# A change to a kernel

A Trainium2 kernel in Tile. Each change is traced through the code before it is run; then its result is given, and at the end why.

## The inputs

From the reference program:

~~~python
D_MODEL = 1024
BATCH = 1
SEQ = 512
DEPTH = 2
N_A_LAYERS = max(1, DEPTH // 2)
N_B_LAYERS = DEPTH - N_A_LAYERS
SSM_GROUP = 16
SSM_GROUPS = D_MODEL // SSM_GROUP
SSM_STATE = 64
STEP_MIN = 1e-3
STEP_MAX = 1e-1
N_HEADS = 16
QK_NOPE_DIM = 64
QK_ROPE_DIM = 32
QK_DIM = QK_NOPE_DIM + QK_ROPE_DIM
V_DIM = 64
Q_LORA_RANK = 384
KV_LORA_RANK = 256
ROPE_THETA = 10000.0
Q_BLOCK = 128
D_FF = -(-8 * D_MODEL // (3 * 256)) * 256
EPS = 1e-6
NEG_INF = -1e30
kernel_name = 'yoco_s5_mla_hybrid'
~~~

The reference program's inputs, by name, type and shape:

~~~text
x: float32 [1, 512, 1024]
positions: int32 [1, 512]
mix_norm: float32 [2, 1024]
ffn_norm: float32 [2, 1024]
ffn_w_gate_up: float32 [2, 1024, 5632]
ffn_w_down: float32 [2, 2816, 1024]
ssm_w_in: float32 [1, 1024, 1024]
ssm_lambda_re: float32 [1, 64, 64]
ssm_lambda_im: float32 [1, 64, 64]
ssm_log_step: float32 [1, 64]
ssm_b_re: float32 [1, 64, 64, 16]
ssm_b_im: float32 [1, 64, 64, 16]
ssm_c_re: float32 [1, 64, 16, 64]
ssm_c_im: float32 [1, 64, 16, 64]
ssm_d: float32 [1, 1024]
ssm_w_glu: float32 [1, 1024, 2048]
kv_in_norm: float32 [1024]
mla_w_kv_a: float32 [1024, 288]
mla_kv_a_norm: float32 [256]
mla_w_kv_b: float32 [256, 2048]
mla_k_nope_norm: float32 [64]
mla_k_rope_norm: float32 [32]
mla_w_q_a: float32 [1, 1024, 384]
mla_q_a_norm: float32 [1, 384]
mla_w_q_b: float32 [1, 384, 1536]
mla_q_nope_norm: float32 [1, 64]
mla_q_rope_norm: float32 [1, 32]
mla_w_o: float32 [1, 1024, 1024]
~~~

## The kernel

This version passes the check below. Parts that the changes do not touch are left out, as marked.

~~~python
from contextlib import ExitStack
import numpy as np
import concourse.bass as bass
from concourse import mybir
F32 = mybir.dt.float32
F32R = mybir.dt.float32r
BF16 = mybir.dt.bfloat16
I32 = mybir.dt.int32
AF = mybir.ActivationFunctionType
ALU = mybir.AluOpType
AX = mybir.AxisListType
PSUM = bass.MemoryType.PSUM
P = 128
D = 1024
S = 512
KD = D // P
DFF = 2816
KF = DFF // P
T = 4
C = S // T
NPAIR = 32
NCT = 8
PPC = NPAIR // NCT
# ... lines 24 to 27 left out
MAGIC = 12582912.0
# ... lines 29 to 33 left out
INV1 = _round12(1.0 / (2.0 * np.pi))
INV2 = _round12(1.0 / (2.0 * np.pi) - INV1)
INV3 = float(np.float32(1.0 / (2.0 * np.pi) - INV1 - INV2))
LN2H = _round12(np.log(2.0))
LN2L = float(np.float32(np.log(2.0) - LN2H))
TWO_PI_DOWN = float(np.nextafter(np.float32(2.0 * np.pi), np.float32(0.0)))
TWO_PI_SAFE = TWO_PI_DOWN * (1.0 - 2.0 ** -22)
def const_table():
# ... lines 42 to 48 stand in the diff
            cols["rep"][r, i, i * 32 + r] = 1.0
    cols["rep"] = cols["rep"].reshape(P, T * P)
    cols["g2mask"] = np.stack([((p // 16) % 2) == g2 for g2 in range(2)], axis=1)
    cols["kdelta"] = (p[:, None] % 16) == np.arange(16)[None, :]
    cols["causal"] = np.where(np.arange(P)[None, :] <= p[:, None], 0.0, -1e30)
    inv = np.float32(10000.0) ** (-np.arange(0, 32, 2, dtype=np.float32) / np.float32(32))
    cols["invfreq"] = np.broadcast_to(inv, (P, 16))
    cols["ones"] = np.ones((P, P))
# ... lines 57 to 61 left out
    return np.concatenate(parts, axis=1), off
_CONST, _COFF = const_table()
class Trunk:
    def __init__(self, ctx, tc, a):
        self.ctx, self.tc, self.nc, self.a = ctx, tc, tc.nc, a
        nc = self.nc
        self.const = ctx.enter_context(tc.tile_pool(name="const", bufs=1))
        self.wp = ctx.enter_context(tc.tile_pool(name="wp", bufs=1))
# ... lines 70 to 75 stand in the diff
        nc.vector.memset(self.halfpi, float(np.pi / 2))
    def c(self, n):
        lo, hi = _COFF[n]
        return self.ct[:, lo:hi]
    def s(self, n):
        lo, hi = self.soff[n]
        return self.sm[:, lo:hi]
    def banks(self, st, **tags):
        self.psp = st.enter_context(self.tc.tile_pool(name="psp", bufs=1, space=PSUM))
        self.nb = tags
    def ps(self, tag="ps"):
        return self.psp.tile([P, 512], F32, name="ps_" + tag, tag=tag, bufs=self.nb[tag])
    def weights(self, src, shape, gain=None):
        nc = self.nc
        cols = int(np.prod(shape))
        w = self.wp.tile([P, 1152], F32, name="w", bufs=4)[:, :cols]
# ... lines 92 to 107 stand in the diff
            kw = {n: d for n, d in zip(names, shape)}
            wh, wl = wh.rearrange(pat, **kw), wl.rearrange(pat, **kw)
        return wh, wl
    def mm3(self, out, lhs, rhs, start, stop):
        nc = self.nc
        (lh, ll), (rh, rl) = lhs, rhs
        nc.tensor.matmul(out=out, lhsT=lh, rhs=rh, start=start, stop=False)
        nc.tensor.matmul(out=out, lhsT=lh, rhs=rl, start=False, stop=False)
        nc.tensor.matmul(out=out, lhsT=ll, rhs=rh, start=False, stop=stop)
    def split(self, hi, lo, src, gain=None):
        nc = self.nc
        if gain is None:
            nc.scalar.activation(out=hi, in_=src, func=AF.Copy)
            nc.vector.tensor_tensor(out=lo, in0=src, in1=hi.bitcast(F32), op=ALU.subtract)
        else:
            nc.scalar.activation(out=hi, in_=src, func=AF.Copy, scale=gain)
            nc.vector.scalar_tensor_tensor(out=lo, in0=src, scalar=gain, in1=hi.bitcast(F32), op0=ALU.mult, op1=ALU.subtract)
    def rsqrt(self, pool, out, src, scale, tag):
        v = self.nc.vector
        shp = list(out.shape)
        x = pool.tile(shp, F32, name=tag + "x")
        t = pool.tile(shp, F32, name=tag + "t")
        y = pool.tile(shp, I32, name=tag + "y")
        v.tensor_scalar(out=x, in0=src, scalar1=scale, scalar2=EPS, op0=ALU.mult, op1=ALU.add)
        v.tensor_scalar(out=y, in0=x.bitcast(I32), scalar1=-0.5, scalar2=1597463007.0, op0=ALU.mult, op1=ALU.add)
        y = y.bitcast(F32)
        for k in range(3):
            v.tensor_tensor(out=t, in0=y, in1=x, op=ALU.mult)
            v.scalar_tensor_tensor(out=t, in0=t, scalar=-0.5, in1=y, op0=ALU.mult, op1=ALU.mult)
            v.scalar_tensor_tensor(out=out if k == 2 else y, in0=t, scalar=1.5, in1=y, op0=ALU.add, op1=ALU.mult)
    def round_off(self, out, src, scale=1.0):
        v = self.nc.vector
        v.tensor_scalar(out=out, in0=src, scalar1=scale, scalar2=MAGIC, op0=ALU.mult, op1=ALU.add)
        v.tensor_scalar(out=out, in0=out, scalar1=-MAGIC, scalar2=None, op0=ALU.add)
# ... lines 142 to 182 left out
    def sincos(self, pool, sin, cos, turns, tag):
        nc = self.nc
        t = pool.tile(list(turns.shape), F32, name=tag + "abs", bufs=1)
        nc.scalar.activation(out=sin, in_=turns, func=AF.Sin, scale=TWO_PI_SAFE)
        nc.scalar.activation(out=t, in_=turns, func=AF.Abs)
        nc.scalar.activation(out=cos, in_=t, func=AF.Sin, scale=-TWO_PI_SAFE, bias=self.halfpi)
    def load(self):
        nc, a = self.nc, self.a
        nc.sync.dma_start(out=self.sm, in_=a["smalls"])
        for k in range(KD):
# ... lines 193 to 222 stand in the diff
            eng.tensor_tensor(out=out, in0=x, in1=y, op=op)
        M_, A_, S_ = ALU.mult, ALU.add, ALU.subtract
        lr, li = self.s("lam_re"), self.s("lam_im")
        step, decay, rho = t32("step"), t32("decay"), t32("rho")
        self.exp_exact(sp, step, self.s("log_step"), "e")
# ... lines 228 to 237 left out
        phi = t32("phi")
        tt(phi, F4, s1, A_)
        phh = sp.tile([P, NPAIR], F32R, name="phh")
        phl = t32("phl")
        v.tensor_copy(out=phh, in_=phi)
        phf = phh.bitcast(F32)
        tt(phl, F4, phf, S_)
        tt(phl, phl, s1, A_)
        sn, cs = t32("sn"), t32("cs")
        self.sincos(sp, sn, cs, ph, "b")
# ... lines 248 to 253 stand in the diff
        v.memset(Ai[:, :, 0], 0.0)
        tt(Ar[:, :, 1], decay, cs, M_)
        tt(Ai[:, :, 1], decay, sn, M_)
        m1, m2 = t32("m1"), t32("m2")
        def cmul(orr, oi, ar, ai, br, bi):
            tt(m1, ar, br, M_)
            tt(m2, ai, bi, M_)
            tt(orr, m1, m2, S_)
# ... lines 262 to 288 left out
        NB = 2
        Wbd = [sp.tile([P, PPC, 2, T, 2, 16], F32, name=f"Wbd{i}") for i in range(NB)]
        Obd = [sp.tile([P, PPC, 2, T, 2, 16], F32, name=f"Obd{i}") for i in range(NB)]
        Kp = [sp.tile([P, PPC, 2 * T - 1, 16], F32, name=f"Kp{i}") for i in range(NB)]
        Xr = [sp.tile([P, PPC, C], F32, name=f"Xr{i}") for i in range(NB)]
        Xi = [sp.tile([P, PPC, C], F32, name=f"Xi{i}") for i in range(NB)]
        for b in range(NB):
            g.memset(Wbd[b], 0.0)
            g.memset(Obd[b], 0.0)
# ... lines 298 to 337 stand in the diff
            nc.sync.dma_start(out=bc, in_=a["ssm_bc"][t])
            B0, B1, C0, C1 = (bc[:, :, j, :] for j in range(4))
            def bb(x, n):
# ... lines 341 to 355 stand in the diff
            tt(eb, bb(C1, T + 1), gg(Ai, T + 1), M_, g)
            tt(E[:, :, 0], ea, eb, S_)
            ea2 = cp.tile([P, PPC, T + 1, 16], F32, name="ea", bufs=1)
            eb2 = cp.tile([P, PPC, T + 1, 16], F32, name="eb", bufs=1)
            tt(ea2, bb(C0, T + 1), gg(Ai, T + 1), M_)
            tt(eb2, bb(C1, T + 1), gg(Ar, T + 1), M_, g)
            v.scalar_tensor_tensor(out=E[:, :, 1].rearrange("p a b c -> p a (b c)"), in0=ea2.rearrange("p a b c -> p a (b c)"),
# ... lines 363 to 371 stand in the diff
                                     lhsT=Wbd[b][:, pp, c, T - 1].rearrange("p a b -> p (a b)"),
                                     rhs=E[:, pp, c, 0:T].rearrange("p a b -> p (a b)"), start=c == 0, stop=c == 1)
# ... lines 374 to 380 stand in the diff
                                 start=i == 0, stop=i == T - 1)
            Tb = cp.tile([P, PPC, T, 2, 16], F32, name="Tb")
            for g2 in range(2):
                for hf in range(2):
# ... lines 385 to 476 stand in the diff
        wgu, wd = a[f"w_gu{l}"], a[f"w_down{l}"]
# ... lines 478 to 491 stand in the diff
                for half in range(2):
# ... lines 493 to 499 stand in the diff
                    nc.tensor.matmul(out=sp, lhsT=self.c("ones"), rhs=acc, start=True, stop=True)
                    with tc.tile_pool(name=f"fr{l}", bufs=1) as rp:
                        self.rsqrt(rp, rstd, sp, 1.0 / D, "fr")
                    tp = st.enter_context(tc.tile_pool(name=f"ft{l}", bufs=2))
                gt = tp.tile([P, S], F32, name="gt")
                sg = tp.tile([P, S], F32, name="sg")
                v.tensor_tensor(out=gt, in0=pss[0], in1=rstd, op=ALU.mult)
                nc.scalar.activation(out=sg, in_=gt, func=AF.Silu)
# ... lines 508 to 511 left out
            for m in range(KD):
                ps = self.ps()
                for part, (k0, k1) in enumerate(((0, 8), (8, 16), (16, KF))):
                    w = self.weights(wd[m, :, k0 * P:k1 * P], (k1 - k0, P))
                    for k in range(k0, k1):
                        self.mm3(ps, (w[0][:, k - k0], w[1][:, k - k0]), (ah[k], al[k]), k == 0, k == KF - 1)
                v.tensor_tensor(out=self.x[:, m], in0=self.x[:, m], in1=ps, op=ALU.add)
    def mla(self):
        tc, nc, a = self.tc, self.nc, self.a
        v, g = nc.vector, nc.gpsimd
        M_, A_, S_ = ALU.mult, ALU.add, ALU.subtract
        ident = self.c("ident")
# ... lines 524 to 536 stand in the diff
            v.tensor_copy(out=posf, in_=pos)
            ang = ip.tile([P, 4, 16], F32, name="ang")
            tt(ang, posf.unsqueeze(2).broadcast_to([P, 4, 16]), self.c("invfreq").unsqueeze(1).broadcast_to([P, 4, 16]), M_)
            _, _, ph = self.turns(ip, ang, "a")
            sn = ip.tile([P, 4, 16], F32, name="sn")
            cs = ip.tile([P, 4, 16], F32, name="cs")
            self.sincos(ip, sn, cs, ph, "a")
            tabs = {}
            for w in ("q", "k"):
                gn = self.s(w + "rope")
                for n, tab, half in (("c1", cs, 0), ("s2", sn, 1), ("s1", sn, 0), ("c2", cs, 1)):
                    z = lp.tile([P, 4, 16], F32, name=f"rt{w}{n}")
                    tt(z, tab, gn[:, 16 * half:16 * half + 16].unsqueeze(1).broadcast_to([P, 4, 16]), M_)
                    tabs[w, n] = z
            maskb = lp.tile([P, P], BF16, name="maskb")
# ... lines 552 to 572 stand in the diff
                    ch = lp.tile([P, S], F32R, name=f"{name}h{m}")
# ... lines 574 to 587 stand in the diff
                                     start=True, stop=True)
            rs = lp.tile([P, 4], F32, name="rs")
            self.rsqrt(ip, rs, cps[:, 0:4], 1.0 / D, "r1")
            rs2 = ip.tile([P, 4], F32, name="rs2")
            tt(rs2, rs, rs, M_)
            tf = lp.tile([P, 3, 4], F32, name="tf")
            tfs = lp.tile([P, 3, 4], F32, name="tfs")
            tmp = ip.tile([P, 2, 4], F32, name="tmp")
            for j, dim in enumerate((RKV, RQ)):
                v.scalar_tensor_tensor(out=tmp[:, j], in0=cps[:, 4 + 4 * j:8 + 4 * j], scalar=1.0 / dim, in1=rs2, op0=M_, op1=M_)
            tr = ip.tile([P, 2, 4], F32, name="tr")
            self.rsqrt(ip, tr, tmp, 1.0, "r2")
            tt(tf[:, 0], tr[:, 0], rs, M_)
            tt(tf[:, 1], tr[:, 1], rs, M_)
# ... lines 602 to 608 stand in the diff
            v.tensor_copy(out=kr.rearrange("p a b -> p (a b)"), in_=kps[:, 0:128])
            krs = ip.tile([P, 4, 32], F32, name="krs")
            tt(krs, kr, kr, M_)
            kss = ip.tile([P, 4], F32, name="kss")
            v.reduce_sum(out=kss, in_=krs, axis=AX.X)
            v.scalar_tensor_tensor(out=kss, in0=kss, scalar=1.0 / 32, in1=rs2, op0=M_, op1=M_)
            ksr = ip.tile([P, 4], F32, name="ksr")
            self.rsqrt(ip, ksr, kss, 1.0, "r3")
            tt(ksr, ksr, rs, M_)
            tt(kr, kr, ksr.unsqueeze(2).broadcast_to([P, 4, 32]), M_)
            krot = lp.tile([P, 4, 32], F32, name="krot")
            t1 = ip.tile([P, 4, 16], F32, name="t1")
            t2 = ip.tile([P, 4, 16], F32, name="t2")
            tt(t1, kr[:, :, 0:16], tabs["k", "c1"], M_)
            tt(t2, kr[:, :, 16:32], tabs["k", "s2"], M_)
            tt(krot[:, :, 0:16], t1, t2, S_)
# ... lines 625 to 634 stand in the diff
        ident = self.c("ident")
# ... lines 636 to 645 stand in the diff
            wq = self.weights(a["w_q_b"][qt], (3, 384))
            Kt = qp.tile([P, 4, 4, 96], F32, name="Kt")
            Qt = qp.tile([P, 4, 4, 96], F32, name="Qt")
            Vt = qp.tile([P, 4, 2, 192], F32, name="Vt")
            ss = qp.tile([P, 3, 4, 4], F32, name="ss")
            g.memset(Vt[:, :, :, 64:128], 0.0)
            g.tensor_copy(out=Kt[:, :, :, 64:96], in_=krot.unsqueeze(2).broadcast_to([P, 4, 4, 32]))
            quarters[qt] = (wkv, wq, Kt, Qt, Vt, ss)
        def proj_kv(qt, b):
            wkv, wq, Kt, Qt, Vt, ss = quarters[qt]
            tk = slice(b * P, (b + 1) * P)
            pk = self.ps("a")
            for k, (ch, cl) in enumerate(low["kv"]):
                self.mm3(pk, (ch[:, tk], cl[:, tk]), (wkv[0][:, k], wkv[1][:, k]), k == 0, k == 1)
            pk4 = pk.rearrange("p (a h d) -> p a h d", a=2, h=4)
            nc.scalar.activation(out=Kt[:, b, :, 0:64], in_=pk4[:, 0], func=AF.Copy)
            nc.scalar.activation(out=Vt[:, b].rearrange("p a (c d) -> p a c d", c=3)[:, :, 0::2, :],
                                 in_=pk4[:, 1].rearrange("p (a c) d -> p a c d", a=2), func=AF.Copy, scale=tf[:, 0, b:b + 1])
            sq = qp.tile([P, 4, 64], F32, name="sqk")
            tt(sq, Kt[:, b, :, 0:64], Kt[:, b, :, 0:64], M_, g)
            v.reduce_sum(out=ss[:, 0, b], in_=sq, axis=AX.X)
        def proj_q(qt, b):
            wkv, wq, Kt, Qt, Vt, ss = quarters[qt]
            tk = slice(b * P, (b + 1) * P)
            pq = self.ps("a")[:, 0:384]
            for k, (ch, cl) in enumerate(low["q"]):
                self.mm3(pq, (ch[:, tk], cl[:, tk]), (wq[0][:, k], wq[1][:, k]), k == 0, k == 2)
            pq3 = pq.rearrange("p (h d) -> p h d", h=4)
            nc.scalar.activation(out=Qt[:, b], in_=pq3, func=AF.Copy)
            sq2 = qp.tile([P, 4, 96], F32, name="sqq")
            nc.scalar.activation(out=sq2, in_=Qt[:, b], func=AF.Square)
            v.reduce_sum(out=ss[:, 1, b], in_=sq2[:, :, 0:64], axis=AX.X)
            v.reduce_sum(out=ss[:, 2, b], in_=sq2[:, :, 64:96], axis=AX.X)
        def close_quarter(qt):
            wkv, wq, Kt, Qt, Vt, ss = quarters[qt]
            sc = qp.tile([P, 3, 4, 4], F32, name="sc")
            tt(ss, ss, tfs.unsqueeze(3).broadcast_to([P, 3, 4, 4]), M_)
            self.rsqrt(qp, sc.rearrange("p a b c -> p (a b c)"), ss.rearrange("p a b c -> p (a b c)"), 1.0, "r4")
            tt(sc, sc, tf.unsqueeze(3).broadcast_to([P, 3, 4, 4]), M_)
            def bc(j, n):
                return sc[:, j].unsqueeze(3).broadcast_to([P, 4, 4, n])
            tt(Kt[:, :, :, 0:64], Kt[:, :, :, 0:64], bc(0, 64), M_, g)
            tt(Qt[:, :, :, 64:96], Qt[:, :, :, 64:96], bc(2, 32), M_)
            q1, q2 = Qt[:, :, :, 64:80], Qt[:, :, :, 80:96]
            r1, r2, r3, r4 = (qp.tile([P, 4, 4, 16], F32, name=f"rq{j}") for j in range(4))
            for o, x, n in ((r1, q1, "c1"), (r2, q2, "s2"), (r3, q1, "s1"), (r4, q2, "c2")):
                tt(o, x, tabs["q", n].unsqueeze(2).broadcast_to([P, 4, 4, 16]), M_)
            tt(q1, r1, r2, S_)
            tt(q2, r3, r4, A_)
            tt(Qt[:, :, :, 0:64], Qt[:, :, :, 0:64], bc(1, 64), M_)
# ... lines 696 to 700 left out
            o = qp.tile([96, S], F32, name=w + "T")
# ... lines 702 to 725 left out
        def turn_p(h, kbs, eng):
            bank = self.ps("pt")
            at = 0
            for kb in kbs:
                for i in range(kb, 4):
                    nc.tensor.transpose(out=bank[:, at + (i - kb) * P:at + (i - kb + 1) * P], in_=heads[h, "p"][i][:, kb * P:(kb + 1) * P],
                                        identity=ident)
                at += S - kb * P
            pt = qp.tile([P, at], F32, name=f"pt{kbs[0]}")
# ... lines 735 to 742 left out
        def values(h):
            Vt = quarters[h // 4][4]
            e, pr = h % 2, (h % 4) // 2
            if e == 0:
                outs[h // 2] = self.ps("po")
            po = outs[h // 2]
            for kb in range(4):
                nc.tensor.matmul(out=po[:, kb * P:], lhsT=Vt[:, kb, pr, 64 * e:64 * e + 128], rhs=heads[h, "t", kb],
# ... lines 751 to 771 stand in the diff
                scores(h + 1)
            if h + 2 < H:
                turn(h + 2, "q")
# ... lines 775 to 779 left out
            if e < 2 and nxt:
                proj_kv(qt + 1, 2 * e)
                proj_q(qt + 1, 2 * e)
            values(h)
            if e < 2 and nxt:
                proj_kv(qt + 1, 2 * e + 1)
# ... lines 786 to 798 stand in the diff
    return w.reshape(K // kt, kt, N).transpose(1, 0, 2)
def layout(i):
    f = {k: np.asarray(v) for k, v in i.items()}
    o = {"consts": _CONST}
    o["xT"] = f["x"][0].T.reshape(KD, P, S).transpose(1, 0, 2)
    def gn(z):
        return z.reshape(NPAIR, P).T
# ... lines 806 to 819 left out
    for n, z in sm.items():
        off[n] = (at, at + z.shape[1])
        at += z.shape[1]
        parts.append(z)
    o["smalls"] = np.concatenate(parts, axis=1)
    bc = [f["ssm_b_re"][0], f["ssm_b_im"][0], f["ssm_c_re"][0].transpose(0, 2, 1), f["ssm_c_im"][0].transpose(0, 2, 1)]
    o["ssm_bc"] = np.stack(bc, axis=2).reshape(NCT, PPC, P, 4, 16).transpose(0, 2, 1, 3, 4)
    w = f["ssm_w_in"][0].reshape(2, 4, P, 4, 256)
    o["w_in"] = w.transpose(3, 0, 2, 1, 4).reshape(8, P, 1024)
    def mslabs(w):
# ... lines 830 to 835 stand in the diff
        o[f"w_gu{l}"] = np.stack([w[:KF], w[KF:]], axis=1).reshape(2 * KF, P, KD * P)
        o[f"w_down{l}"] = mslabs(f["ffn_w_down"][l])
    o["positions"] = f["positions"][0].reshape(4, P).T
    w = f["mla_w_kv_a"]
    o["w_kv_a"] = mslabs(w[:, :RKV])
    o["w_kr_a"] = kmaj(w[:, RKV:]).reshape(1, P, KD * 32)
# ... lines 842 to 874 left out
~~~

## The check

Each version is built for the chip and then run in the instruction-level simulator with its race detector on. The run must end, and the outputs must be finite and agree with the reference within bounds. A version can fail by a data race, a semaphore race, a deadlock, NaN or inf, wrong values, a read of memory that it has not written, or a refusal by the build. The simulator fills memory that was never written with NaN and refuses most reads of bytes that still belong to an earlier tile. Tile gives a tile its slot at its first write; tiles of one tag take their slots in the order in which the code first writes them, while other ready work may be reordered; a deadlock over slots is found when the kernel is built.

## Change 1, to the kernel above

~~~diff
--- before.py
+++ after.py
@@ -42,7 +42,7 @@
     p = np.arange(P)
     cols = {}
     cols["ident"] = np.eye(P)
-    cols["kvec"] = np.broadcast_to(np.arange(C), (P, C))
+    cols["kvec"] = np.broadcast_to(np.concatenate([np.arange(16), 16 * np.arange(8)]), (P, 24))
     cols["rep"] = np.zeros((P, T, P))
     for i in range(T):
         for r in range(32):
@@ -70,6 +70,7 @@
         self.ct = self.const.tile([P, _CONST.shape[1]], F32, name="ctab")
         self.sm = self.const.tile([P, a["smalls"].shape[1]], F32, name="smalls")
         self.x = self.const.tile([P, KD, S], F32, name="x")
+        self.hp = ctx.enter_context(tc.tile_pool(name="hp", bufs=1))
         self.eps = self.const.tile([P, 1], F32, name="eps")
         nc.vector.memset(self.eps, EPS)
         self.halfpi = self.const.tile([P, 1], F32, name="halfpi")
@@ -92,16 +93,12 @@
         nc.sync.dma_start(out=w, in_=src)
         wh = self.wp.tile([P, 1152], F32R, name="wh", bufs=2)[:, :cols]
         wl = self.wp.tile([P, 1152], F32R, name="wl", bufs=2)[:, :cols]
-        if gain is None:
-            nc.scalar.activation(out=wh, in_=w, func=AF.Copy)
-            nc.vector.tensor_tensor(out=wl, in0=w, in1=wh.bitcast(F32), op=ALU.subtract)
-        else:
-            m = cols // len(gain)
-            for k, g in enumerate(gain):
-                sl = slice(k * m, (k + 1) * m)
-                nc.scalar.activation(out=wh[:, sl], in_=w[:, sl], func=AF.Copy, scale=g)
-                nc.vector.scalar_tensor_tensor(out=wl[:, sl], in0=w[:, sl], scalar=g, in1=wh[:, sl].bitcast(F32),
-                                               op0=ALU.mult, op1=ALU.subtract)
+        if gain is not None:
+            m = cols // gain.shape[1]
+            wv = w.rearrange("p (k m) -> p k m", m=m)
+            nc.gpsimd.tensor_tensor(out=wv, in0=wv, in1=gain.unsqueeze(2).broadcast_to([P, gain.shape[1], m]), op=ALU.mult)
+        nc.scalar.activation(out=wh, in_=w, func=AF.Copy)
+        nc.vector.tensor_tensor(out=wl, in0=w, in1=wh.bitcast(F32), op=ALU.subtract)
         if len(shape) > 1:
             names = "abcd"[:len(shape)]
             pat = f"p ({' '.join(names)}) -> p {' '.join(names)}"
@@ -193,30 +190,65 @@
             nc.sync.dma_start(out=self.x[:, k, :], in_=a["xT"][:, k, :])
             if k == 0:
                 nc.scalar.dma_start(out=self.ct, in_=a["consts"])
-    def sumsq(self, pool, k, acc):
+    def pair(self, k, name):
+        return [self.hp.tile([P, S], F32R, name=f"{name}{x}{k}", tag=f"h{x}{k}") for x in "hl"]
+    def sumsq(self, k, src=None, acc=None, n="acc"):
         nc = self.nc
-        sq = pool.tile([P, S], F32, name="sq", bufs=2)
-        nc.scalar.activation(out=sq, in_=self.x[:, k, :], func=AF.Square)
         if k == 0:
-            nc.vector.tensor_copy(out=acc, in_=sq)
-        else:
-            nc.vector.tensor_tensor(out=acc, in0=acc, in1=sq, op=ALU.add)
+            acc = self.hp.tile([P, S], F32, name=n)
+            nc.scalar.activation(out=acc, in_=self.x[:, k, :] if src is None else src, func=AF.Square)
+            return acc
+        sq = self.hp.tile([P, S], F32, name="sq", bufs=2)
+        nc.scalar.activation(out=sq, in_=self.x[:, k, :] if src is None else src, func=AF.Square)
+        nc.gpsimd.tensor_tensor(out=acc, in0=acc, in1=sq, op=ALU.add)
+        return acc
+    def normed(self, gain, name):
+        hs, acc = [], None
+        for k in range(KD):
+            h = self.pair(k, name)
+            self.split(h[0], h[1], self.x[:, k], None if gain is None else self.s(gain)[:, k:k + 1])
+            acc = self.sumsq(k, acc=acc)
+            hs.append(h)
+        return hs, acc
     def s5(self):
-        tc, nc = self.tc, self.nc
+        tc, nc, a = self.tc, self.nc, self.a
         with ExitStack() as st:
-            self.banks(st, ps=8)
+            self.banks(st, x=4, g=4)
             zp = st.enter_context(tc.tile_pool(name="s5z", bufs=1))
             with ExitStack() as inner:
-                zh, zl = self.s5_core(inner, zp)
-            self.glu(zp, zh, zl)
+                zs, gps = self.s5_core(inner, zp)
+            for m in range(KD):
+                if m >= 2:
+                    gps = []
+                    for gsel in range(2):
+                        w = self.weights(a["w_glu"][2 * m + gsel], (KD, P))
+                        ps = self.ps("x")
+                        for k in range(KD):
+                            self.mm3(ps, (w[0][:, k], w[1][:, k]), zs[k], k == 0, k == KD - 1)
+                        gps.append(ps)
+                val, gate = gps[2 * m:2 * m + 2] if m < 2 else gps
+                sg = zp.tile([P, S], F32, name="sg", bufs=2)
+                nc.scalar.activation(out=sg, in_=gate, func=AF.Sigmoid)
+                nc.vector.tensor_tensor(out=sg, in0=val, in1=sg, op=ALU.mult)
+                nc.vector.tensor_tensor(out=self.x[:, m], in0=self.x[:, m], in1=sg, op=ALU.add)
     def s5_core(self, st, zp):
         tc, nc, a = self.tc, self.nc, self.a
         v, g = nc.vector, nc.gpsimd
-        p1 = st.enter_context(tc.tile_pool(name="s5a", bufs=1))
         sp = st.enter_context(tc.tile_pool(name="s5s", bufs=1))
-        hh = [zp.tile([P, T, C], F32R, name=f"hh{k}") for k in range(KD)]
-        hl = [zp.tile([P, T, C], F32R, name=f"hl{k}") for k in range(KD)]
-        U = p1.tile([P, NPAIR, T, 2, 16], F32, name="U")
+        hs, acc = [], None
+        for k in range(KD):
+            h = self.pair(k, "s")
+            self.split(*[z.rearrange("p (i c) -> p i c", i=T) for z in h], self.x[:, k].rearrange("p (c i) -> p i c", i=T),
+                       self.s("mix0")[:, k:k + 1])
+            hs.append([z.rearrange("p (i c) -> p i c", i=T) for z in h])
+            acc = self.sumsq(k, acc=acc)
+        w_in = {0: [self.weights(a["w_in"][hf], (4, 256)) for hf in range(2)]}
+        rs = sp.tile([P, T], F32, name="rs")
+        ssp = self.ps("x")
+        for i in range(T):
+            nc.tensor.matmul(out=ssp[:, i:i + 1], lhsT=acc.rearrange("p (c i) -> p i c", i=T)[:, i, :],
+                             rhs=self.c("ones")[:, 0:1], start=True, stop=True)
+        self.rsqrt(sp, rs, ssp[:, 0:T], 1.0 / D, "n")
         def t32(n):
             return sp.tile([P, NPAIR], F32, name=n)
         def tt(out, x, y, op, eng=v):
@@ -248,6 +280,23 @@
         self.exp_exact(sp, decay, ls, "e")
         v.tensor_scalar(out=ls4, in0=ls, scalar1=float(T), scalar2=None, op0=M_)
         self.exp_exact(sp, rho, ls4, "e")
+        tb = ExitStack()
+        tp = tb.enter_context(tc.tile_pool(name="s5t", bufs=1))
+        rt = tp.tile([P, NPAIR, 24], F32, name="rt")
+        kb = self.c("kvec").unsqueeze(1).broadcast_to([P, NPAIR, 24])
+        ru = tp.tile([P, NPAIR, 24], F32, name="ru")
+        def b24(x):
+            return x.unsqueeze(2).broadcast_to([P, NPAIR, 24])
+        tt(ru, kb, b24(phi), M_)
+        self.round_off(rt, ru)
+        tt(ru, kb, b24(phf), M_)
+        tt(rt, ru, rt, S_)
+        tt(ru, kb, b24(phl), M_)
+        tt(rt, rt, ru, A_)
+        bsn = sp.tile([P, NPAIR, 24], F32, name="bsn")
+        bcs = sp.tile([P, NPAIR, 24], F32, name="bcs")
+        self.sincos(tp, bsn, bcs, rt, "r")
+        tb.close()
         Ar = sp.tile([P, NPAIR, T + 1], F32, name="Ar")
         Ai = sp.tile([P, NPAIR, T + 1], F32, name="Ai")
         v.memset(Ar[:, :, 0], 1.0)
@@ -298,40 +347,27 @@
             g.memset(Kp[b], 0.0)
             g.memset(Xr[b][:, :, 0:1], 0.0)
             g.memset(Xi[b][:, :, 0:1], 0.0)
-        ini = ExitStack()
-        ip = ini.enter_context(tc.tile_pool(name="s5i", bufs=1))
-        acc = ip.tile([P, S], F32, name="acc")
-        for k in range(KD):
-            gk = self.s("mix0")[:, k:k + 1]
-            xk = self.x[:, k, :].rearrange("p (c i) -> p i c", i=T)
-            self.split(hh[k], hl[k], xk, gk)
-            self.sumsq(ip, k, acc)
-        rs = sp.tile([P, T], F32, name="rs")
-        ssp = self.ps()
-        for i in range(T):
-            nc.tensor.matmul(out=ssp[:, i:i + 1], lhsT=acc.rearrange("p (c i) -> p i c", i=T)[:, i, :],
-                             rhs=self.c("ones")[:, 0:1], start=True, stop=True)
-        self.rsqrt(sp, rs, ssp[:, 0:T], 1.0 / D, "n")
-        ini.close()
         cp = st.enter_context(tc.tile_pool(name="s5c", bufs=2))
-        for q in range(4):
-            ws = [self.weights(a["w_in"][2 * q + hf], (4, 256)) for hf in range(2)]
-            for i2 in range(2):
-                ups = self.ps()
-                for j in range(2):
+        ident = self.c("ident")
+        Us, coef, states, zs, gps = {}, {}, {}, [], []
+        def project(half):
+            q, i2 = divmod(half, 2)
+            if q not in w_in:
+                w_in[q] = [self.weights(a["w_in"][2 * q + hf], (4, 256)) for hf in range(2)]
+            if i2 == 0:
+                Us[q] = cp.tile([P, 2 * PPC, T, 2, 16], F32, name="U")
+            ups = self.ps("x")
+            for j in range(2):
+                for k in range(KD):
+                    w = w_in[q][k // 4]
                     i = 2 * i2 + j
-                    for k in range(KD):
-                        w = ws[k // 4]
-                        self.mm3(ups[:, j * 256:(j + 1) * 256], (hh[k][:, i, :], hl[k][:, i, :]),
-                                 (w[0][:, k % 4, :], w[1][:, k % 4, :]), k == 0, k == KD - 1)
-                for j in range(2):
-                    i = 2 * i2 + j
-                    nc.scalar.activation(out=U[:, 8 * q:8 * q + 8, i, :, :],
-                                         in_=ups[:, j * 256:(j + 1) * 256].rearrange("p (a b k) -> p a b k", a=8, b=2),
-                                         func=AF.Copy, scale=rs[:, i:i + 1])
-        ident = self.c("ident")
-        zh, zl = [], []
-        for t in range(NCT):
+                    self.mm3(ups[:, j * 256:(j + 1) * 256], (hs[k][0][:, i, :], hs[k][1][:, i, :]),
+                             (w[0][:, k % 4, :], w[1][:, k % 4, :]), k == 0, k == KD - 1)
+            for j in range(2):
+                i = 2 * i2 + j
+                nc.scalar.activation(out=Us[q][:, :, i, :, :], in_=ups[:, j * 256:(j + 1) * 256].rearrange("p (a b k) -> p a b k", a=8, b=2),
+                                     func=AF.Copy, scale=rs[:, i:i + 1])
+        def coefs(t):
             pr = slice(t * PPC, (t + 1) * PPC)
             b = t % NB
             bc = cp.tile([P, PPC, 4, 16], F32, name="bc")
@@ -341,15 +377,14 @@
                 return x.unsqueeze(2).broadcast_to([P, PPC, n, 16])
             def gg(x, n):
                 return x[:, pr, :].unsqueeze(3).broadcast_to([P, PPC, n, 16])
-            ma = cp.tile([P, PPC, T, 16], F32, name="wa", tag="ea", bufs=1)
-            mb = cp.tile([P, PPC, T, 16], F32, name="wb", tag="eb", bufs=1)
+            W = cp.tile([P, PPC, 2, T, 16], F32, name="W", bufs=1)
             for c, (x, y, op) in enumerate(((B0, B1, S_), (B1, B0, A_))):
+                ma = cp.tile([P, PPC, T, 16], F32, name="wa", tag="ea", bufs=1)
+                mb = cp.tile([P, PPC, T, 16], F32, name="wb", tag="eb", bufs=1)
                 tt(ma, bb(x, T), gg(Gr, T), M_)
                 tt(mb, bb(y, T), gg(Gi, T), M_, g)
-                for g2 in range(2):
-                    h = slice(64 * g2, 64 * g2 + 64)
-                    tt(Wbd[b][h, :, c, :, g2, :], ma[h], mb[h], op, g)
-            E = cp.tile([P, PPC, 2, T + 1, 16], F32, name="E")
+                tt(W[:, :, c], ma, mb, op, g)
+            E = cp.tile([P, PPC, 2, T + 1, 16], F32, name="E", bufs=1)
             ea = cp.tile([P, PPC, T + 1, 16], F32, name="ea", bufs=1)
             eb = cp.tile([P, PPC, T + 1, 16], F32, name="eb", bufs=1)
             tt(ea, bb(C0, T + 1), gg(Ar, T + 1), M_)
@@ -363,9 +398,28 @@
                                    scalar=-1.0, in1=eb2.rearrange("p a b c -> p a (b c)"), op0=M_, op1=S_)
             for g2 in range(2):
                 h = slice(64 * g2, 64 * g2 + 64)
+                nc.scalar.activation(out=Wbd[b][h].rearrange("p a c i g k -> p (a c i) g k")[:, :, g2, :],
+                                     in_=W[h].rearrange("p a c i k -> p (a c i) k"), func=AF.Copy)
                 for c in range(2):
                     nc.scalar.activation(out=Obd[b][h, :, c, :, g2, :], in_=E[h, :, c, 1:, :], func=AF.Copy)
-            kps = self.ps()
+            Sn = cp.tile([P, PPC, C], F32, name="Sn")
+            Cs = cp.tile([P, PPC, C], F32, name="Cs")
+            t1 = cp.tile([P, PPC, C], F32, name="t1", bufs=1)
+            t2 = cp.tile([P, PPC, C], F32, name="t2", bufs=1)
+            def lo16(x):
+                return x[:, pr, 0:16].unsqueeze(2).broadcast_to([P, PPC, 8, 16])
+            def hi16(x):
+                return x[:, pr, 16:24].unsqueeze(3).broadcast_to([P, PPC, 8, 16])
+            for o, x, y in ((Cs, bcs, bcs), (t1, bsn, bsn), (Sn, bsn, bcs), (t2, bcs, bsn)):
+                tt(o.rearrange("p a (b c) -> p a b c", b=8), lo16(x), hi16(y), M_)
+            tt(Cs, Cs, t1, S_, g)
+            tt(Sn, Sn, t2, A_, g)
+            coef[t] = (E, Sn, Cs)
+        def matrices(t):
+            pr = slice(t * PPC, (t + 1) * PPC)
+            b = t % NB
+            E = coef[t][0]
+            kps = self.ps("x")
             for pp in range(PPC):
                 for c in range(2):
                     nc.tensor.matmul(out=kps[0:32, pp * 64:pp * 64 + 64],
@@ -374,7 +428,15 @@
             kv4 = kps[0:32, 0:256].rearrange("p (a b c) -> p a b c", a=PPC, b=T)
             v.tensor_copy(out=Kp[b][0:32, :, T:, :], in_=kv4[:, :, 1:, :])
             tt(Kp[b][0:32, :, T - 1, :], kv4[:, :, 0, :], DI[0:32, pr, :], A_)
-            tps = self.ps()
+            WT = []
+            for c in range(2):
+                ps_w = self.ps("x")
+                for pp in range(PPC):
+                    nc.tensor.transpose(out=ps_w[:, pp * P:(pp + 1) * P], in_=Wbd[b][:, pp, c].rearrange("p a b c -> p (a b c)"), identity=ident)
+                w = cp.tile([P, PPC, P], F32, name=f"WT{c}", bufs=1)
+                nc.scalar.activation(out=w.rearrange("p a b -> p (a b)"), in_=ps_w, func=AF.Copy)
+                WT.append(w)
+            tps = self.ps("x")
             for i in range(T):
                 nc.tensor.matmul(out=tps[:, 0:256], lhsT=self.c("rep")[0:32, i * P:(i + 1) * P],
                                  rhs=Kp[b][0:32, :, T - 1 - i:2 * T - 1 - i, :].rearrange("p a b c -> p a (b c)"),
@@ -385,92 +447,87 @@
                     nc.scalar.activation(out=Tb[:, :, 2 * hf:2 * hf + 2, g2, :],
                                          in_=tps[:, 0:256].rearrange("p (a b c) -> p a b c", a=PPC, b=T)[:, :, 2 * hf:2 * hf + 2, :],
                                          func=AF.Copy, scale=self.c("g2mask")[:, g2:g2 + 1])
-            rt = cp.tile([P, PPC, C], F32, name="rt", bufs=1)
-            kvec = self.c("kvec")
+            coef[t] += (WT, Tb)
+        def scan(t):
+            b = t % NB
+            _, Sn, Cs, WT, _ = coef[t]
+            uT = cp.tile([P, PPC, C], F32, name="uT")
+            ps_u = self.ps("x")
             for pp in range(PPC):
-                j = t * PPC + pp
-                v.tensor_scalar(out=rt[:, pp], in0=kvec, scalar1=phi[:, j:j + 1], scalar2=MAGIC, op0=M_, op1=A_)
-            v.tensor_scalar(out=rt, in0=rt, scalar1=-MAGIC, scalar2=None, op0=A_)
-            for pp in range(PPC):
-                j = t * PPC + pp
-                v.scalar_tensor_tensor(out=rt[:, pp], in0=kvec, scalar=phf[:, j:j + 1], in1=rt[:, pp], op0=M_, op1=S_)
-                v.scalar_tensor_tensor(out=rt[:, pp], in0=kvec, scalar=phl[:, j:j + 1], in1=rt[:, pp], op0=M_, op1=A_)
-            Sn = cp.tile([P, PPC, C], F32, name="Sn")
-            Cs = cp.tile([P, PPC, C], F32, name="Cs")
-            self.sincos(cp, Sn, Cs, rt, "r")
-            uT = cp.tile([P, PPC, C], F32, name="uT")
-            ps_u = self.ps()
-            for pp in range(PPC):
-                nc.tensor.transpose(out=ps_u[:, pp * C:(pp + 1) * C], in_=U[:, t * PPC + pp].rearrange("p a b c -> p (a b c)"), identity=ident)
+                nc.tensor.transpose(out=ps_u[:, pp * C:(pp + 1) * C],
+                                    in_=Us[t // 2][:, (t % 2) * PPC + pp].rearrange("p a b c -> p (a b c)"), identity=ident)
             nc.scalar.activation(out=uT.rearrange("p a b -> p (a b)"), in_=ps_u, func=AF.Copy)
-            WT = []
-            for c in range(2):
-                ps_w = self.ps()
-                for pp in range(PPC):
-                    nc.tensor.transpose(out=ps_w[:, pp * P:(pp + 1) * P], in_=Wbd[b][:, pp, c].rearrange("p a b c -> p (a b c)"), identity=ident)
-                w = cp.tile([P, PPC, P], F32, name=f"WT{c}")
-                nc.scalar.activation(out=w.rearrange("p a b -> p (a b)"), in_=ps_w, func=AF.Copy)
-                WT.append(w)
             V = []
             for c in range(2):
-                ps_v = self.ps()
+                ps_v = self.ps("x")
                 for pp in range(PPC):
                     nc.tensor.matmul(out=ps_v[:, pp * C:(pp + 1) * C], lhsT=WT[c][:, pp], rhs=uT[:, pp], start=True, stop=True)
                 V.append(ps_v.rearrange("p (a b) -> p a b", a=PPC))
-            ra = cp.tile([P, PPC, C], F32, name="ra")
-            rb = cp.tile([P, PPC, C], F32, name="rb")
-            rc = cp.tile([P, PPC, C], F32, name="rc")
-            rd = cp.tile([P, PPC, C], F32, name="rd")
+            ra, rb, rc, rd = (cp.tile([P, PPC, C], F32, name=n) for n in ("ra", "rb", "rc", "rd"))
             tt(ra, V[0], Cs, M_)
+            tt(rd, V[0], Sn, M_)
             tt(rb, V[1], Sn, M_)
             tt(rc, V[1], Cs, M_)
-            tt(rd, V[0], Sn, M_)
             tt(ra, ra, rb, A_, g)
             tt(rc, rc, rd, S_, g)
-            for pp in range(PPC):
-                rj = rho[:, t * PPC + pp:t * PPC + pp + 1].broadcast_to([P, C])
-                v.tensor_tensor_scan(out=ra[:, pp], data0=rj, data1=ra[:, pp], initial=0.0, op0=M_, op1=A_)
-                v.tensor_tensor_scan(out=rc[:, pp], data0=rj, data1=rc[:, pp], initial=0.0, op0=M_, op1=A_)
+            for z in (ra, rc):
+                for pp in range(PPC):
+                    rj = rho[:, t * PPC + pp:t * PPC + pp + 1].broadcast_to([P, C])
+                    v.tensor_tensor_scan(out=z[:, pp], data0=rj, data1=z[:, pp], initial=0.0, op0=M_, op1=A_)
             n = C - 1
             xr, xi = Xr[b][:, :, 1:], Xi[b][:, :, 1:]
             tt(xr, ra[:, :, :n], Cs[:, :, :n], M_)
+            tt(xi, ra[:, :, :n], Sn[:, :, :n], M_)
             tt(rb[:, :, :n], rc[:, :, :n], Sn[:, :, :n], M_)
-            tt(xi, ra[:, :, :n], Sn[:, :, :n], M_)
             tt(rd[:, :, :n], rc[:, :, :n], Cs[:, :, :n], M_)
             tt(xr, xr, rb[:, :, :n], S_, g)
             tt(xi, xi, rd[:, :, :n], A_, g)
-            ps_y = self.ps()
+            states[t] = uT
+        def outputs(t):
+            b = t % NB
+            Tb, uT = coef[t][4], states[t]
+            ps_y = self.ps("x")
             for pp in range(PPC):
                 o = ps_y[:, pp * P:(pp + 1) * P]
                 nc.tensor.matmul(out=o, lhsT=uT[:, pp], rhs=Tb[:, pp].rearrange("p a b c -> p (a b c)"), start=True, stop=False)
                 nc.tensor.matmul(out=o, lhsT=Xr[b][:, pp], rhs=Obd[b][:, pp, 0].rearrange("p a b c -> p (a b c)"), start=False, stop=False)
                 nc.tensor.matmul(out=o, lhsT=Xi[b][:, pp], rhs=Obd[b][:, pp, 1].rearrange("p a b c -> p (a b c)"), start=False, stop=True)
-            Y = cp.tile([P, T, PPC, 32], F32, name="Y")
+            Y = cp.tile([P, T, PPC, 32], F32, name="Y", bufs=1)
             nc.scalar.activation(out=Y.rearrange("p j a k -> p a j k"), in_=ps_y.rearrange("p (a j k) -> p a j k", a=PPC, j=T),
                                  func=AF.Gelu_apprx_tanh)
-            ps_z = self.ps()
+            ps_z = self.ps("x")
             for j in range(T):
                 nc.tensor.transpose(out=ps_z[:, j * C:(j + 1) * C], in_=Y[:, j].rearrange("p a k -> p (a k)"), identity=ident)
-            zv = ps_z.rearrange("p (j c) -> p c j", j=T)
-            zh.append(zp.tile([P, S], F32R, name=f"hh{t}"))
-            zl.append(zp.tile([P, S], F32R, name=f"hl{t}"))
-            self.split(zh[t].rearrange("p (c j) -> p c j", j=T), zl[t].rearrange("p (c j) -> p c j", j=T), zv)
-        return zh, zl
-    def glu(self, pool, zh, zl):
-        nc, a = self.nc, self.a
-        for m in range(KD):
-            pss = []
-            for gsel in range(2):
-                w = self.weights(a["w_glu"][2 * m + gsel], (KD, P))
-                ps = self.ps()
-                for k in range(KD):
-                    self.mm3(ps, (w[0][:, k], w[1][:, k]), (zh[k], zl[k]), k == 0, k == KD - 1)
-                pss.append(ps)
-            sg = pool.tile([P, S], F32, name="sg", bufs=2)
-            nc.scalar.activation(out=sg, in_=pss[1], func=AF.Sigmoid)
-            t = pool.tile([P, S], F32, name="sgt", bufs=2)
-            nc.vector.tensor_tensor(out=t, in0=pss[0], in1=sg, op=ALU.mult)
-            nc.vector.tensor_tensor(out=self.x[:, m], in0=self.x[:, m], in1=t, op=ALU.add)
+            z = [zp.tile([P, S], F32R, name=f"z{x}{t}") for x in "hl"] if t < 2 else self.pair(t - 2, "z")
+            self.split(*[y.rearrange("p (c j) -> p c j", j=T) for y in z], ps_z.rearrange("p (j c) -> p c j", j=T))
+            zs.append(z)
+        def partial(k):
+            if k == 0:
+                gps.extend(self.ps("g") for _ in range(4))
+            w = self.weights(a["w_glu4"][k], (4, P))
+            for m in range(4):
+                self.mm3(gps[m], (w[0][:, m], w[1][:, m]), zs[k], k == 0, k == KD - 1)
+        coefs(0)
+        coefs(1)
+        project(0)
+        project(1)
+        matrices(0)
+        scan(0)
+        for t in range(NCT):
+            if t + 1 < NCT:
+                matrices(t + 1)
+            if t < 3:
+                project(2 * t + 2)
+                project(2 * t + 3)
+            if t + 1 < NCT:
+                scan(t + 1)
+            if t > 0:
+                partial(t - 1)
+            outputs(t)
+            if t + 2 < NCT:
+                coefs(t + 2)
+        partial(NCT - 1)
+        return zs, gps
     def ffn(self, l):
         tc, nc, a = self.tc, self.nc, self.a
         v = nc.vector
@@ -478,14 +535,9 @@
         with ExitStack() as st:
             self.banks(st, ps=8)
             fp = st.enter_context(tc.tile_pool(name=f"ffn{l}", bufs=1))
-            hh = [fp.tile([P, S], F32R, name=f"fh{k}") for k in range(KD)]
-            hl = [fp.tile([P, S], F32R, name=f"fl{k}") for k in range(KD)]
             ah = [fp.tile([P, S], F32R, name=f"ah{k}") for k in range(KF)]
             al = [fp.tile([P, S], F32R, name=f"al{k}") for k in range(KF)]
-            acc = fp.tile([P, S], F32, name="acc")
-            for k in range(KD):
-                self.split(hh[k], hl[k], self.x[:, k], self.s(f"ffn{l}")[:, k:k + 1])
-                self.sumsq(fp, k, acc)
+            hs, acc = self.normed(f"ffn{l}", "f")
             rstd = fp.tile([P, S], F32, name="rstd")
             for j in range(KF):
                 pss = []
@@ -493,7 +545,7 @@
                     w = self.weights(wgu[2 * j + half], (KD, P))
                     ps = self.ps()
                     for k in range(KD):
-                        self.mm3(ps, (w[0][:, k], w[1][:, k]), (hh[k], hl[k]), k == 0, k == KD - 1)
+                        self.mm3(ps, (w[0][:, k], w[1][:, k]), hs[k], k == 0, k == KD - 1)
                     pss.append(ps)
                 if j == 0:
                     sp = self.ps()
@@ -524,13 +576,11 @@
         def tt(out, x, y, op, eng=v):
             eng.tensor_tensor(out=out, in0=x, in1=y, op=op)
         with ExitStack() as st:
-            mp = st.enter_context(tc.tile_pool(name="mla", bufs=1))
-            hh = [mp.tile([P, S], F32R, name=f"mh{k}") for k in range(KD)]
-            hl = [mp.tile([P, S], F32R, name=f"ml{k}") for k in range(KD)]
-            ini, pst = ExitStack(), ExitStack()
-            self.banks(pst, ps=8)
+            self.banks(st, s=3, pt=2, po=1, a=2)
+            hs, acc = self.normed(None, "m")
             lp = st.enter_context(tc.tile_pool(name="mlal", bufs=1))
-            ip = ini.enter_context(tc.tile_pool(name="mlai", bufs=1))
+            self.qp = st.enter_context(tc.tile_pool(name="mlaq", bufs=2))
+            ip = st.enter_context(tc.tile_pool(name="mlai", bufs=1))
             pos = ip.tile([P, 4], I32, name="pos")
             nc.scalar.dma_start(out=pos, in_=a["positions"])
             posf = ip.tile([P, 4], F32, name="posf")
@@ -552,21 +602,17 @@
             identb = lp.tile([P, P], BF16, name="identb")
             g.tensor_copy(out=maskb, in_=self.c("causal"))
             g.tensor_copy(out=identb, in_=ident)
-            acc = ip.tile([P, S], F32, name="acc")
-            for k in range(KD):
-                self.split(hh[k], hl[k], self.x[:, k])
-                self.sumsq(ip, k, acc)
             low = {}
             sacc = {}
             kr_raw = ip.tile([32, S], F32, name="krraw")
             for name, gain, gn, nt in (("q", "mix1", "qa", 3), ("kr", "kvin", None, 1), ("kv", "kvin", "kva", 2)):
                 M = 32 if name == "kr" else P
-                gains = [self.s(gain)[:, k:k + 1] for k in range(KD)]
+                gains = self.s(gain)
                 for m in range(nt):
                     w = self.weights(a["w_" + name + "_a"][m], (KD, M), gains)
-                    ps = self.ps()
+                    ps = self.ps("a")
                     for k in range(KD):
-                        self.mm3(ps[0:M], (w[0][:, k], w[1][:, k]), (hh[k], hl[k]), k == 0, k == KD - 1)
+                        self.mm3(ps[0:M], (w[0][:, k], w[1][:, k]), hs[k], k == 0, k == KD - 1)
                     if name == "kr":
                         nc.scalar.activation(out=kr_raw, in_=ps[0:32], func=AF.Copy)
                         continue
@@ -574,14 +620,8 @@
                     cl = lp.tile([P, S], F32R, name=f"{name}l{m}")
                     self.split(ch, cl, ps, self.s(gn)[:, m:m + 1])
                     low.setdefault(name, []).append((ch, cl))
-                    sq = ip.tile([P, S], F32, name="sq", bufs=2)
-                    nc.scalar.activation(out=sq, in_=ps, func=AF.Square)
-                    if m == 0:
-                        sacc[name] = ip.tile([P, S], F32, name=name + "acc")
-                        g.tensor_copy(out=sacc[name], in_=sq)
-                    else:
-                        tt(sacc[name], sacc[name], sq, A_, g)
-            cps = self.ps()
+                    sacc[name] = self.sumsq(m, ps, sacc.get(name), name + "acc")
+            cps = self.ps("s")
             for j, z in enumerate((acc, sacc["kv"], sacc["q"])):
                 for b in range(4):
                     nc.tensor.matmul(out=cps[:, 4 * j + b:4 * j + b + 1], lhsT=z[:, b * P:(b + 1) * P], rhs=self.c("ones")[:, 0:1],
@@ -602,7 +642,7 @@
             v.tensor_copy(out=tf[:, 2], in_=tf[:, 1])
             for j, dim in enumerate((64, 64, 32)):
                 v.scalar_tensor_tensor(out=tfs[:, j], in0=tf[:, j], scalar=1.0 / dim, in1=tf[:, j], op0=M_, op1=M_)
-            kps = self.ps()
+            kps = self.ps("s")
             for b in range(4):
                 nc.tensor.transpose(out=kps[:, 32 * b:32 * b + 32], in_=kr_raw[:, b * P:(b + 1) * P], identity=ident[0:32, 0:32])
             kr = ip.tile([P, 4, 32], F32, name="kr")
@@ -625,10 +665,8 @@
             tt(t1, kr[:, :, 0:16], tabs["k", "s1"], M_)
             tt(t2, kr[:, :, 16:32], tabs["k", "c2"], M_)
             tt(krot[:, :, 16:32], t1, t2, A_)
-            ini.close()
-            pst.close()
-            self.attention(st, mp, low, krot, tabs, tf, tfs, maskb, identb)
-    def attention(self, st, mp, low, krot, tabs, tf, tfs, maskb, identb):
+            self.attention(low, krot, tabs, tf, tfs, maskb, identb)
+    def attention(self, low, krot, tabs, tf, tfs, maskb, identb):
         tc, nc, a = self.tc, self.nc, self.a
         v, g = nc.vector, nc.gpsimd
         M_, A_, S_ = ALU.mult, ALU.add, ALU.subtract
@@ -636,10 +674,8 @@
         scale = 96.0 ** -0.5
         def tt(out, x, y, op, eng=v):
             eng.tensor_tensor(out=out, in0=x, in1=y, op=op)
-        qp = st.enter_context(tc.tile_pool(name="mlaq", bufs=2))
-        pst = ExitStack()
-        self.banks(pst, s=3, pt=2, po=1, a=2)
-        oh, ol = [], []
+        qp = self.qp
+        os = []
         quarters, heads, outs = {}, {}, {}
         def open_quarter(qt):
             wkv = self.weights(a["w_kv_b"][qt], (2, 512))
@@ -751,21 +787,21 @@
                                  start=e == 0 and kb == 0, stop=e == 1 and kb == 3)
             if e == 1:
                 j = h // 2
-                oh.append(mp.tile([P, S], F32R, name=f"mh{j}"))
-                ol.append(mp.tile([P, S], F32R, name=f"ml{j}"))
-                self.split(oh[j], ol[j], po)
-        open_quarter(0)
-        for b in range(4):
-            proj_kv(0, b)
-            proj_q(0, b)
-        close_quarter(0)
+                os.append(self.pair(j, "o"))
+                self.split(os[j][0], os[j][1], po)
+        for qt in range(2):
+            open_quarter(qt)
+            for b in range(4):
+                proj_kv(qt, b)
+                proj_q(qt, b)
+            close_quarter(qt)
         for h in range(2):
             turn(h, "q")
             turn(h, "k")
         scores(0)
         for h in range(H):
             qt, e = divmod(h, 4)
-            nxt = qt + 1 < 4
+            nxt = 1 < qt + 1 < 4
             if e == 0 and nxt:
                 open_quarter(qt + 1)
             if h + 1 < H:
@@ -786,13 +822,11 @@
                 proj_q(qt + 1, 2 * e + 1)
                 if e == 1:
                     close_quarter(qt + 1)
-        pst.close()
-        self.banks(st, ps=8)
         for m in range(KD):
             w = self.weights(a["w_o"][m], (KD, P))
-            ps = self.ps()
+            ps = self.ps(("s", "s", "s", "pt", "pt", "a", "a", "s")[m])
             for k in range(KD):
-                self.mm3(ps, (w[0][:, k], w[1][:, k]), (oh[k], ol[k]), k == 0, k == KD - 1)
+                self.mm3(ps, (w[0][:, k], w[1][:, k]), os[k], k == 0, k == KD - 1)
             tt(self.x[:, m], self.x[:, m], ps, A_)
 def kmaj(w, kt=P):
     K, N = w.shape
@@ -830,6 +864,7 @@
         K, N = w.shape
         return w.reshape(K // P, P, N // P, P).transpose(2, 1, 0, 3).reshape(N // P, P, (K // P) * P)
     g = mslabs(f["ssm_w_glu"][0])
+    o["w_glu4"] = np.stack([g[0], g[KD], g[1], g[KD + 1]]).reshape(4, P, KD, P).transpose(2, 1, 0, 3).reshape(KD, P, 4 * P)
     o["w_glu"] = np.stack([g[:KD], g[KD:]], axis=1).reshape(2 * KD, P, KD * P)
     for l in range(2):
         w = mslabs(f["ffn_w_gate_up"][l])
~~~

### Trace

1. Hunks in order.
- const: `kvec` becomes 24 wide.
- `__init__`: new pool `hp`, bufs=1, held for the whole kernel.
- `weights`: gain becomes one gpsimd multiply in place on `w`.
- `pair`, `sumsq`, `normed`: tags `hh0..hl7`, `acc`, `sq` (2 slots), later `qacc` and `kvacc`, all in `hp`.
- `s5`: PSUM tags x=4, g=4; the loop body becomes `project`, `coefs`, `matrices`, `scan`, `outputs`, `partial`.
- s5 rotation tables: `bsn`, `bcs` in `sp`; `rt`, `ru` in pool `s5t`, closed before `cp` opens.
- ffn: pairs from `hp`.
- mla: one PSUM split s=3, pt=2, po=1, a=2; `ip` stays open; two quarters are prepared first.
- layout: `w_glu4`.

2. `weights`. With `gain` [P,8] and cols 1024, m=128; for `kr`, cols 256, m=32. `wv` and the broadcast agree. All operands are SBUF, so gpsimd may run it. The next lines read the scaled `w`, a dependency Tile tracks.

3. Rotation tables. Column c equals 16·(c//16)+(c%16). `lo16` gives c%16 and `hi16` gives 16·(c//16). cos = cs·cs − sn·sn and sin = sn·cs + cs·sn: `Cs`, `t1`, `Sn`, `t2` match. The turns are reduced by `round_off` of k·phi, then phf and phl parts, as before. Values hold.

4. Pair tags in s5. Does z evict an s pair that is still needed? `outputs(2)` writes `pair(0,"z")` into tag `hh0`. Its old readers are the halves 0 to 7; halves 6 and 7 are issued at t=2 by `project(2*t+2)` and `project(2*t+3)`, ahead of `outputs(2)`. s6 and s7 are replaced only in ffn. No cycle here.

5. Tag `E`, bufs=1. `coefs(0)`, then `coefs(1)`, precede `matrices(0)`, which reads E of t=0. The first write of E1 waits for the kps matmuls of `matrices(0)`. Do those need anything from `coefs(1)`? They need `Wbd[0]`, E0 and an x bank. Bank order is ssp, ups0, ups1, kps: none waits for E1. Ready work may pass the blocked vector write, so E0 is released. For t≥2, `coefs(t+2)` follows `matrices(t+1)` in the code. Not a deadlock.

6. Tag `U`, bufs=2. `Us[2]` at `project(4)`, t=1, replaces `Us[0]`, read by `scan(0)` and `scan(1)`, both earlier. `Us[3]` at `project(6)`, t=2, replaces `Us[1]`, still to be read by `scan(3)`, later in that trip. The activations of ups6 and ups7 wait, holding two x banks. `matrices(3)` used four banks; ups6, ups7 and ps_u take the first three. ps_u's bank is freed by the WT1 copy, whose own slot was freed by `scan(2)`. The transposes of `scan(3)` read `Us[1]` into that bank, `Us[1]` is released, and both activations proceed. The cycle is open.

7. Persistent buffers. `Obd[b]` and `Wbd[b]` are rewritten in `coefs(t+2)` after `outputs(t)`; `Xr[b]` by `scan(t+1)` after `outputs(t-1)`; `WT` (one slot) by `matrices(t+1)` after `scan(t)`; `Tb` and `uT` have two slots, with readers two trips back. All are ordered by tracked accesses.

8. `partial`. Four `g` tiles sit in four banks, one accumulation group each, `start` at k==0 and `stop` at k==7. `w_glu4` orders g0, gKD, g1, gKD+1, and `gps[2*m:2*m+2]` picks value then gate. `zs[7]` is written before `partial(NCT - 1)`. Correct.

9. Space in s5, bytes per partition. The Trainium skill's SBUF page gives about 208 KiB usable, 212,992, after the descriptor scratch.
- const: 954·4 = 3,816 plus x 16,384 plus two scalars 8 = 20,208, without `smalls`.
- wp: 4·4,608 + 2·4,608 + 2·4,608 = 36,864.
- hp: 16 pairs' tiles, acc, two sq, qacc, kvacc: 21·2,048 = 43,008.
- zp: four z tiles and two sg: 12,288.
- cp: U 8,192; bc 2,048; W 2,048; ea and eb 2,560; E 2,560; Sn and Cs 8,192; t1 and t2 4,096; WT 4,096; Tb 4,096; uT 4,096; ra to rd 16,384; Y 2,048: 60,416.
- sp, from what the printed lines name or index: bsn and bcs 6,144; Wbd 8,192; Obd 8,192; Kp 3,584; Xr and Xi 8,192; Ar and Ai 1,280; Gr and Gi about 1,024; DI about 2,048; fifteen [P,32] tiles 1,920; babs 128; rs and its temporaries 64: 40,768.
Sum: 213,552, already 560 above the limit. `smalls` holds at least three 32-wide rows, five 8-wide gains, 5 and two 32-wide ropes: about 820 more.

10. Is that count consistent with the passing code? The same items before: const 20,624, wp 36,864, zp 40,960, U 16,384, sp 34,624, cp 58,880 (E, WT, Y twice, plus rt and rabs 4,096): 208,336, with `smalls` about 209,150. That leaves roughly 3.8 KB for the unprinted temporaries. The change adds 5,216: hp +43,008, zp −28,672, U pool −16,384, tables +6,144, cp +1,536, const −416. The old total fits and the new one does not. The pools are nested in this window, and `hp` must keep room for `qacc` and `kvacc` while s5's pools stand above it, as far as the printed code shows. The exact allocator limit and the declarations of DI and Gr are left out.

11. ffn: 90,112 + 2,048 + 12,288, plus hp, wp and const, is about 204.5 thousand bytes with no `smalls`: it fits.

12. mla. `os` pairs replace m pairs after the low-rank projections have read them. `Kt` of quarter 2 opens at h=4, after heads 0 to 3 are done. Eight banks are used. Its space sum cannot be formed from the printed lines.

13. Weighing. Ordering, slots and values close. The s5 footprint in steps 9 and 10 passes 208 KiB by more than a kilobyte on the printed lines alone, and it would be met at build time, before any instruction runs. The forecast is a build refusal for lack of SBUF; the doubt is in the allocator's exact limit and in whether pools reserve later tags up front.

Verdict before the run: the build refuses it (chance of passing: 42 in 100).

### Result

The version was refused by the build.

~~~text
ValueError: Not enough space for pool "s5c" with 59 kb per partition, max_allocated=0 in MemoryType.SB. There was 55.34375 kb per partition left
  Pool allocated at kernel.py:350
  line 906, in kernel: trunk(tc, args, off, out)
  line 885, in trunk: with ExitStack() as ctx:
~~~

## Trying a fix

Step 9 found it: its 60,416 bytes for `cp` are the message's 59 kb for "s5c". Left are 55.34375 kb, or 56,672, so 3,744 must go. `rb` and `rd` are written and read only inside one `scan`; one slot each saves 4,096.

~~~diff
--- before.py
+++ after.py
@@ -464,5 +464,6 @@
                     nc.tensor.matmul(out=ps_v[:, pp * C:(pp + 1) * C], lhsT=WT[c][:, pp], rhs=uT[:, pp], start=True, stop=True)
                 V.append(ps_v.rearrange("p (a b) -> p a b", a=PPC))
-            ra, rb, rc, rd = (cp.tile([P, PPC, C], F32, name=n) for n in ("ra", "rb", "rc", "rd"))
+            ra, rb, rc, rd = (cp.tile([P, PPC, C], F32, name=n, bufs=k)
+                              for n, k in (("ra", 2), ("rb", 1), ("rc", 2), ("rd", 1)))
             tt(ra, V[0], Cs, M_)
             tt(rd, V[0], Sn, M_)
~~~

`s5c` falls to 56,320 bytes, 352 below what was left. A later `scan` writes `rb` and `rd` only after the gpsimd reads of the earlier one, all earlier in the code, so no slot cycle is added. The main risk is a refusal that this one hid: in mla, `hp`, `mlal`, `mlaq` and `mlai` now stand together, and a rough count with likely sizes for left-out tiles comes close to the limit. Passing is somewhat more likely than not. Chance of passing: 60 in 100.

The patched version passed the check.

The run confirms that two slots fewer cure the refusal; the patched version was not run on a chip. The whole change stays. What goes is overlap: the next `scan` must wait before it rewrites `rb` or `rd`. The feared refusal in mla did not come, though that count guessed at left-out tile sizes. No run tested the other hunks alone.

## Why change 1 failed

A pool is refused when its bytes per partition, slots included, exceed what the pools still open leave. The rule comes from the message. In the passing kernel `hh` and `hl` lived in `zp`, whose tags the outputs reused by name, and no `hp` stood beside them. The move is not the whole growth: `hp`, less what `zp` gave up, adds 14,336 bytes, the old `U` pool frees 16,384, the tables take 6,144, `cp` grows by 1,536 and `const` shrinks by 416, which gives the net 5,216.

On a chip. The build refuses this version, so no program exists and nothing reaches a chip.

The trace in hindsight. Steps 9 and 10 decided it. The total of 213,552, the excess of 560 bytes, the roughly 820 bytes of `smalls` and the net growth of 5,216 recount correctly. One detail of step 7 is off: the old `Tb` and `uT` are last read by `outputs(t-1)`, one trip before `matrices(t+1)` and `scan(t+1)` rewrite their slots, not two; the ordering it concludes still holds.

With a limit of about 212,800 bytes, the message puts about 156,100 outside `cp`. The printed items with `smalls` give about 153,956, so about 2,200 bytes are unprinted, which fits the passing kernel too. That supports, but does not prove, that `hp` reserves `qacc` and `kvacc` up front.

The `sp` items `DI`, `Gr`, `Gi` and the fifteen small tiles rested partly on left-out lines, so "on the printed lines alone" in step 13 says too much. The patched version keeps the lines that steps 4 to 8 rely on, and its pass settles for the check that they do not fail. It also settles that mla, whose sum step 12 left open, fits.

To carry over. When a change moves tiles into a longer-lived pool, or adds tiles or slots, add up every pool open at the widest point in bytes, later tags and extra slots included, and compare with the space left. Look for scratch tiles whose every use lies within one call, and ask whether they need a second slot.
